# FFN input phase: when the last sub-product of the first pass is evicted, how fast operands are prepared, and how the queued conv, gate and y-sum work is paced

A Trainium2 kernel in Tile, reviewed for correctness before it was run.

## The reference

~~~python
import jax, jax.numpy as jnp
from jax import lax
import numpy as np
D_MODEL = 1024
BATCH = 1
SEQ = 1024
DEPTH = 1
DEC_BATCH = 1
DEC_SEQ = 64
PAST_LEN = 512
CHUNK = 64
RET_HEADS = 4
RET_DK = 128
RET_DV = 128
GLA_HEADS = 4
GLA_DK = 64
GLA_DV = 128
GLA_RANK = 16
GLA_TAU = 16.0
D_FF = 2816
CONV_W = 3
ROPE_BASE = 10000.0
EPS = 1e-6
RET_W = RET_HEADS * RET_DV
GLA_W = GLA_HEADS * GLA_DV
MIX_W = RET_W + GLA_W
IN_WIDTHS = (RET_HEADS * RET_DK, RET_HEADS * RET_DK, RET_W, RET_W,
             GLA_HEADS * GLA_DK, GLA_HEADS * GLA_DK, GLA_W, GLA_W, GLA_RANK)
D_IN = sum(IN_WIDTHS)
kernel_name = "hybrid_retention_gla_convffn_stream_step"
def _rmsnorm(x, g):
    xf = x.astype(jnp.float32)
    y = xf * lax.rsqrt(jnp.mean(xf * xf, axis=-1, keepdims=True) + EPS)
    return (y * g.astype(jnp.float32)).astype(x.dtype)
def _split_in(z):
    outs, off = [], 0
    for w in IN_WIDTHS:
        outs.append(z[..., off:off + w])
        off += w
    return outs
def _heads(t, h):
    b, T, w = t.shape
    return t.reshape(b, T, h, w // h).transpose(0, 2, 1, 3)
def _merge(t):
    b, h, T, d = t.shape
    return t.transpose(0, 2, 1, 3).reshape(b, T, h * d)
def _rotary(t, pos):
    d = t.shape[-1]
    inv = ROPE_BASE ** (-jnp.arange(0, d, 2, dtype=jnp.float32) / d)
    ang = pos.astype(jnp.float32)[:, None] * inv[None, :]
    cos, sin = jnp.cos(ang), jnp.sin(ang)
    t1, t2 = t[..., : d // 2], t[..., d // 2:]
    return jnp.concatenate([t1 * cos - t2 * sin, t1 * sin + t2 * cos], axis=-1)
def _to_chunks(t, L):
    b, h, T, d = t.shape
    return t.reshape(b, h, T // L, L, d).transpose(2, 0, 1, 3, 4)
def _from_chunks(t):
    n, b, h, L, d = t.shape
    return t.transpose(1, 2, 0, 3, 4).reshape(b, h, n * L, d)
def _head_groupnorm(o):
    mu = jnp.mean(o, axis=-1, keepdims=True)
    var = jnp.mean(jnp.square(o - mu), axis=-1, keepdims=True)
    return (o - mu) * lax.rsqrt(var + EPS)
def _head_rms(o):
    return o * lax.rsqrt(jnp.mean(o * o, axis=-1, keepdims=True) + EPS)
def _retention(q, k, v, r0):
    T = q.shape[2]
    L = min(CHUNK, T)
    log_g = jnp.log1p(-jnp.power(2.0, -5.0 - jnp.arange(RET_HEADS, dtype=jnp.float32)))
    idx = jnp.arange(L, dtype=jnp.float32)
    diff = idx[:, None] - idx[None, :]
    causal = diff >= 0
    dmat = jnp.where(causal, jnp.exp(log_g[:, None, None] * jnp.where(causal, diff, 0.0)), 0.0)
    xi = jnp.exp(log_g[:, None] * (idx + 1.0))[:, :, None]
    zeta = jnp.exp(log_g[:, None] * (L - 1.0 - idx))[:, :, None]
    g_L = jnp.exp(log_g * L)[:, None, None]
    def step(r, qkv):
        qc, kc, vc = qkv
        s = jnp.einsum('bhid,bhjd->bhij', qc, kc) * dmat
        o = jnp.einsum('bhij,bhje->bhie', s, vc) + jnp.einsum('bhid,bhde->bhie', qc, r) * xi
        r = g_L * r + jnp.einsum('bhjd,bhje->bhde', kc * zeta, vc)
        return r, o
    r, o = lax.scan(step, r0, (_to_chunks(q, L), _to_chunks(k, L), _to_chunks(v, L)))
    return _from_chunks(o), r
def _gla(q, k, v, log_a, s0):
    T = q.shape[2]
    L = min(CHUNK, T)
    causal = jnp.tril(jnp.ones((L, L), dtype=bool))[None, None, :, :, None]
    def step(s, inp):
        qc, kc, vc, ac = inp
        b = jnp.cumsum(ac, axis=2)
        bL = b[:, :, -1:, :]
        inter = jnp.einsum('bhtd,bhde->bhte', qc * jnp.exp(b), s)
        rel = jnp.where(causal, b[:, :, :, None, :] - b[:, :, None, :, :], -jnp.inf)
        att = jnp.einsum('bhtd,bhsd,bhtsd->bhts', qc, kc, jnp.exp(rel))
        o = inter + jnp.einsum('bhts,bhse->bhte', att, vc)
        s = jnp.exp(bL[:, :, 0, :])[..., None] * s + jnp.einsum('bhsd,bhse->bhde', kc * jnp.exp(bL - b), vc)
        return s, o
    s, o = lax.scan(step, s0, (_to_chunks(q, L), _to_chunks(k, L), _to_chunks(v, L), _to_chunks(log_a, L)))
    return _from_chunks(o), s
def _layer(x, c, pos0, r0, s0, conv0, w_ada, b_ada, g_norm_mix, w_in, w_a2, b_a2,
           g_ret_norm, g_gla_norm, w_out, g_norm_ffn, w_ffn_in, conv_w, conv_b, w_ffn_out):
    T = x.shape[1]
    dt = x.dtype
    f32 = jnp.float32
    mod = jnp.einsum('bd,de->be', jax.nn.silu(c), w_ada) + b_ada
    sh1, sc1, g1, sh2, sc2, g2 = jnp.split(mod[:, None, :], 6, axis=-1)
    h = _rmsnorm(x, g_norm_mix) * (1.0 + sc1) + sh1
    z = jnp.einsum('btd,de->bte', h, w_in).astype(f32)
    rq, rk, rv, rg, gq, gk, gv, gr, ga = _split_in(z)
    pos = pos0 + jnp.arange(T, dtype=jnp.int32)
    q_r = _rotary(_heads(rq, RET_HEADS), pos)
    k_r = _rotary(_heads(rk, RET_HEADS), pos) * (RET_DK ** -0.5)
    o_r, r_new = _retention(q_r, k_r, _heads(rv, RET_HEADS), r0.astype(f32))
    o_r = _merge(_head_groupnorm(o_r)) * g_ret_norm.astype(f32) * jax.nn.silu(rg)
    log_a = jax.nn.log_sigmoid(jnp.einsum('btr,re->bte', ga, w_a2.astype(f32)) + b_a2.astype(f32)) / GLA_TAU
    o_g, s_new = _gla(_heads(gq, GLA_HEADS) * (GLA_DK ** -0.5), _heads(gk, GLA_HEADS),
                      _heads(gv, GLA_HEADS), _heads(log_a, GLA_HEADS), s0.astype(f32))
    o_g = _merge(_head_rms(o_g)) * g_gla_norm.astype(f32) * jax.nn.silu(gr)
    mix = jnp.concatenate([o_r, o_g], axis=-1).astype(dt)
    x = x + g1 * jnp.einsum('bte,ed->btd', mix, w_out)
    h2 = _rmsnorm(x, g_norm_ffn) * (1.0 + sc2) + sh2
    a, up = jnp.split(jnp.einsum('btd,df->btf', h2, w_ffn_in), 2, axis=-1)
    buf = jnp.concatenate([conv0.astype(a.dtype), a], axis=1)
    conv = conv_b + conv_w[0] * buf[:, 0:T]
    for j in range(1, CONV_W):
        conv = conv + conv_w[j] * buf[:, j:j + T]
    y = jax.nn.silu(conv) * up
    x = x + g2 * jnp.einsum('btf,fd->btd', y, w_ffn_out)
    return x, r_new.astype(r0.dtype), s_new.astype(s0.dtype), buf[:, T:]
def setup_inputs(seed: int = 0) -> dict:
    key = jax.random.key(seed)
    ks = jax.random.split(key, 24)
    n = jax.random.normal
    f = jnp.float32
    return {
        "x_prompt": n(ks[0], (BATCH, SEQ, D_MODEL), f),
        "x_sample": n(ks[1], (DEC_BATCH, DEC_SEQ, D_MODEL), f),
        "c_prompt": n(ks[2], (BATCH, D_MODEL), f),
        "c_sample": n(ks[3], (DEC_BATCH, D_MODEL), f),
        "state_ret": 0.5 * n(ks[4], (DEPTH, DEC_BATCH, RET_HEADS, RET_DK, RET_DV), f),
        "state_gla": 0.5 * n(ks[5], (DEPTH, DEC_BATCH, GLA_HEADS, GLA_DK, GLA_DV), f),
        "cache_ffn_conv": n(ks[6], (DEPTH, DEC_BATCH, CONV_W - 1, D_FF), f),
        "w_ada": 0.3 * D_MODEL ** -0.5 * n(ks[7], (DEPTH, D_MODEL, 6 * D_MODEL), f),
        "b_ada": 0.02 * n(ks[8], (DEPTH, 6 * D_MODEL), f),
        "g_norm_mix": 1.0 + 0.05 * n(ks[9], (DEPTH, D_MODEL), f),
        "w_in": D_MODEL ** -0.5 * n(ks[10], (DEPTH, D_MODEL, D_IN), f),
        "w_a2": GLA_RANK ** -0.5 * n(ks[11], (DEPTH, GLA_RANK, GLA_HEADS * GLA_DK), f),
        "b_a2": 0.1 * n(ks[12], (DEPTH, GLA_HEADS * GLA_DK), f),
        "g_ret_norm": 1.0 + 0.05 * n(ks[13], (DEPTH, RET_W), f),
        "g_gla_norm": 1.0 + 0.05 * n(ks[14], (DEPTH, GLA_W), f),
        "w_out": MIX_W ** -0.5 * n(ks[15], (DEPTH, MIX_W, D_MODEL), f),
        "g_norm_ffn": 1.0 + 0.05 * n(ks[16], (DEPTH, D_MODEL), f),
        "w_ffn_in": D_MODEL ** -0.5 * n(ks[17], (DEPTH, D_MODEL, 2 * D_FF), f),
        "conv_w": 0.5 * n(ks[18], (DEPTH, CONV_W, D_FF), f),
        "conv_b": 0.02 * n(ks[19], (DEPTH, D_FF), f),
        "w_ffn_out": D_FF ** -0.5 * n(ks[20], (DEPTH, D_FF, D_MODEL), f),
        "g_final": 1.0 + 0.05 * n(ks[21], (D_MODEL,), f),
    }
def reference(x_prompt, x_sample, c_prompt, c_sample, state_ret, state_gla, cache_ffn_conv,
              w_ada, b_ada, g_norm_mix, w_in, w_a2, b_a2, g_ret_norm, g_gla_norm, w_out,
              g_norm_ffn, w_ffn_in, conv_w, conv_b, w_ffn_out, g_final):
    bp = x_prompt.shape[0]
    xp, xs = x_prompt, x_sample
    rp_l, sp_l, cp_l, rs_l, ss_l, cs_l = [], [], [], [], [], []
    for l in range(DEPTH):
        params = (w_ada[l], b_ada[l], g_norm_mix[l], w_in[l], w_a2[l], b_a2[l], g_ret_norm[l],
                  g_gla_norm[l], w_out[l], g_norm_ffn[l], w_ffn_in[l], conv_w[l], conv_b[l], w_ffn_out[l])
        r0p = jnp.zeros((bp, RET_HEADS, RET_DK, RET_DV), x_prompt.dtype)
        s0p = jnp.zeros((bp, GLA_HEADS, GLA_DK, GLA_DV), x_prompt.dtype)
        c0p = jnp.zeros((bp, CONV_W - 1, D_FF), x_prompt.dtype)
        xp, rp, sp, cp = _layer(xp, c_prompt, 0, r0p, s0p, c0p, *params)
        xs, rs, ss, cs = _layer(xs, c_sample, PAST_LEN, state_ret[l], state_gla[l], cache_ffn_conv[l], *params)
        rp_l.append(rp); sp_l.append(sp); cp_l.append(cp)
        rs_l.append(rs); ss_l.append(ss); cs_l.append(cs)
    y_prompt = _rmsnorm(xp, g_final)
    y_sample = _rmsnorm(xs, g_final)
    return (y_prompt, y_sample, jnp.stack(rp_l), jnp.stack(sp_l), jnp.stack(cp_l),
            jnp.stack(rs_l), jnp.stack(ss_l), jnp.stack(cs_l))
_drawn_inputs = setup_inputs
def setup_inputs(seed=0):
    import zlib
    import numpy as np
    out = dict(_drawn_inputs(seed))
    spreads = {}
    factors = {'state_gla': 5.733,
     'cache_ffn_conv': 5.81,
     'g_ret_norm': 8.0,
     'g_gla_norm': 8.0,
     'conv_b': 34.574}
    for name, (base, spread) in spreads.items():
        noise = np.random.default_rng([zlib.crc32(name.encode()), seed]).standard_normal(out[name].shape)
        drawn = base * np.exp(spread * noise) if base else spread * noise
        out[name] = __import__('jax').numpy.asarray(drawn.astype(out[name].dtype))
    for name, factor in factors.items():
        out[name] = (out[name] * factor).astype(out[name].dtype)
    return out
~~~

## The kernel before

This version passed the check below.

Parts that the change does not touch are left out, as marked.

~~~python
from contextlib import ExitStack
from functools import partial
from types import SimpleNamespace
import numpy as np
import concourse.bass as bass
import concourse.tile as tile
from concourse import mybir
from concourse.masks import make_identity
from concourse._compat import with_exitstack
F32 = mybir.dt.float32
F32R = mybir.dt.float32r
I32 = mybir.dt.int32
AF = mybir.ActivationFunctionType
ALU = mybir.AluOpType
PSUM = bass.MemoryType.PSUM
P = 128
D = 1024
KD = D // P
SEQ = 1024
SMP = 64
CW = 384
NC3 = 3
WID = (384, 384, 320)
FF = 2816
NF = FF // P
EPS = 1e-6
RH = 4
DK = 128
GTAU = 16.0
PAST = 512
ROPE_BASE = 10000.0
LEVELS = (64, 32, 16, 8, 4, 2, 1)
C_RQ, C_RK, C_RV, C_RG, C_GQ, C_GK, C_GV, C_GR, C_GA = (
    0, 512, 1024, 1536, 2048, 2304, 2560, 3072, 3584)
LOG_G = [float(np.log1p(-(2.0 ** (-5.0 - h)))) for h in range(RH)]
LOW_WAIT = 1.0
NORM_STEP = 1.5
PIECE_STEP = 1.0
PIECE_STEP_RET = 0.5
KK_ON_VECTOR = (1, 3, 5)
H_AHEAD = 3
WA_BUFS = 4
WH_BUFS = 2
WL_BUFS = 2
QBD_BUFS = 3
LEVELS_AHEAD = 2
OUT_AHEAD = 0
LEVEL_STEP = 0.3
OUT_STEP = 1.0
RET_STEP = 0.8
RET_WAIT = 0.3
PIECE_WAIT = 5.0
DMA_LATE = 0.6
VEC_AT = 9.0
NORM1_AT = 2
SLACK = 0
LOADS_AT = 9.0
RET_TAIL = 1.0
GLA_TAIL = 2.0
VECTOR_LIMIT = 1.0
SCALAR_LIMIT = 2.0
LEVEL_LIMIT = 1.0
OUT_LIMIT = 1.0
LEVEL_LATE = 0.3
TABLE_LOAD = 1.3
DECAYS_FIRST = 3
class Engine:
# ... lines 68 to 70 left out
    def __getattr__(self, name):
        call = getattr(self.eng, name)
        def emit(*args, **kw):
            out = kw["out"] if "out" in kw else args[0]
            n = int(np.prod(out.shape[1:]))
            self.busy = max(self.busy, self.flow.t) + self.fixed + n / self.rate
            return call(*args, **kw)
        return emit
    def after(self, *others):
        self.busy = max([self.busy] + [e.busy + 0.1 for e in others])
    def behind(self):
        return self.busy - self.flow.t
class Flow:
# ... lines 84 to 104 left out
    def until(self, cond):
        it = 0
        while not cond():
            it += 1
            assert it < 2000
            self.t = max(self.t, min(s[1] for s in self.side if not s[3]))
            self.tick()
    def drain(self, *ss):
        self.until(lambda: all(s[2] for s in ss))
class Order:
# ... lines 115 to 122 left out
    def emit(self):
        for o in reversed(self.ops):
            o.rank += o.cost
            for d in o.deps:
                d.rank = max(d.rank, o.rank + o.late)
        left = list(self.ops)
        def start(o):
            t = max([self.t[o.eng], o.at] + [d.end + o.late for d in o.deps])
            if o.get:
                got, n = self.got[o.get[0]], self.bufs[o.get[0]]
                if len(got) >= n:
                    t = max(t, self.freed[o.get[0], got[-n]] + 0.1)
            return t
        def ready(o):
# ... lines 137 to 142 left out
        while left:
            can = [(start(o), o) for o in left if ready(o)]
            t, o = min(can, key=lambda c: c[0])
            if o.eng != "SP":
                t, o = max(((u, p) for u, p in can if p.eng == o.eng and u <= t + self.slack),
                           key=lambda c: c[1].rank)
            left.remove(o)
# ... lines 150 to 163 left out
):
# ... lines 165 to 167 left out
    T = nc.tensor
    V = Engine(flow, nc.vector, 960.0, 0.08)
    S = Engine(flow, nc.scalar, 1200.0, 0.09)
    G = Engine(flow, nc.gpsimd, 470.0, 0.09)
    const = ctx.enter_context(tc.tile_pool(name="const", bufs=1))
    act_ctx, early_ctx, psum_ctx = ExitStack(), ExitStack(), ExitStack()
    wp = ctx.enter_context(tc.tile_pool(name="wp", bufs=3))
    actp = act_ctx.enter_context(tc.tile_pool(name="actp", bufs=48, side="right"))
    small = early_ctx.enter_context(tc.tile_pool(name="small", bufs=4))
    mxg = early_ctx.enter_context(tc.tile_pool(name="mxg", bufs=12))
    ps_mm = psum_ctx.enter_context(tc.tile_pool(name="ps_mm", bufs=3, space=PSUM))
    ps_sc = psum_ctx.enter_context(tc.tile_pool(name="ps_sc", bufs=2, space=PSUM))
    ps_o = psum_ctx.enter_context(tc.tile_pool(name="ps_o", bufs=2, space=PSUM))
    ps_st = psum_ctx.enter_context(tc.tile_pool(name="ps_st", bufs=1, space=PSUM))
    def bank(pool=ps_mm, tag="mm"):
        return pool.tile([P, 512], F32, tag=tag, name=tag)
    ident = const.tile([P, P], F32, name="ident")
    make_identity(nc, ident)
    ones = const.tile([P, 1], F32, name="ones")
# ... lines 187 to 189 left out
    def mm(out, lhsT, rhs, start, stop, more=False):
        T.matmul(out, lhsT, rhs, start=start, stop=stop, skip_group_check=more)
        n = int(np.prod(rhs.shape[1:]))
        flow.t += max(n / 2400 + 0.0025, 0.108) if rhs.dtype == F32R else max(n / 600, 0.213)
    def tr(out, in_, n=P):
        T.transpose(out=out, in_=in_, identity=ident[0:n, 0:n])
# ... lines 196 to 207 left out
    def ring_load(src, nk, ncol):
        assert ring_free()
        raw = wp.tile([P, nk, ncol], F32, tag="raw", name="raw", bufs=3)
# ... lines 211 to 223 left out
    def split_unit():
# ... lines 225 to 227 left out
        hi = wp.tile([P, nk, ncol], F32R, tag="hi", name="hi", bufs=3)
        lo = wp.tile([P, nk, ncol], F32R, tag="lo", name="lo", bufs=3)
# ... lines 230 to 261 left out
    def act_pair():
        return (actp.tile([P, CW], F32R, tag="act", name="act_hi"),
                actp.tile([P, CW], F32R, tag="act", name="act_lo"))
    smallp = [small]
    def rsqrt_steps(v, n, tag, out, w=P):
        ii = smallp[0].tile([P, n], I32, tag=tag + "i", name=tag + "i", bufs=2)[0:w]
# ... lines 268 to 270 left out
        jj = smallp[0].tile([P, n], I32, tag=tag + "j", name=tag + "j", bufs=2)[0:w]
# ... lines 272 to 274 left out
        for it in range(3):
            V.busy += 0.36
            yield
            a = smallp[0].tile([P, n], F32, tag=f"{tag}a", name=tag + "a", bufs=2)[0:w]
# ... lines 279 to 282 left out
            r2 = smallp[0].tile([P, n], F32, tag=f"{tag}r", name=tag + "r", bufs=3)[0:w]
# ... lines 284 to 291 left out
    cr = const.tile([16, P], F32, name="cr")
# ... lines 293 to 295 left out
    qkp = attn_ctx.enter_context(tc.tile_pool(name="qkp", bufs=3, reuse_waits="tile"))
    head_ctx = ExitStack()
    headp = head_ctx.enter_context(tc.tile_pool(name="headp", bufs=1, reuse_waits="tile"))
    xs = {}
    def load_x(t):
        xt = xs[t] = headp.tile([P, D], F32, tag="xs", name="xs", bufs=6)
# ... lines 302 to 307 left out
    def wa_load(which, q, half):
        wa = wt[which, q, half] = headp.tile([P, 4, 256], F32, tag="wa", name="wa", bufs=WA_BUFS)
# ... lines 310 to 314 left out
    v1r = const.tile([82, P], F32, name="v1r")
# ... lines 316 to 327 left out
    csil = const.tile([P, KD, 2], F32, name="csil")
# ... lines 329 to 332 left out
    v1 = const.tile([P, NV1], F32, name="v1")
    bp1 = const.tile([P, 48], F32, name="bp1")
    ghalf = const.tile([P, 4], F32, name="ghalf")
# ... lines 336 to 345 left out
    A1 = const.tile([P, KD, 2], F32, name="A1")
    B1 = const.tile([P, KD, 2], F32, name="B1")
    A2 = const.tile([P, KD, 2], F32, name="A2")
    B2 = const.tile([P, KD, 2], F32, name="B2")
    G1 = const.tile([P, KD, 2], F32, name="G1")
    G2 = const.tile([P, KD, 2], F32, name="G2")
# ... lines 352 to 364 left out
    def norm_sum(c, j):
        if c not in ssqs:
            ssqs[c] = small.tile([P, 3], F32, tag="ssq", name="ssq", bufs=3)
        junk = qkp.tile([P, D], mybir.dt.bfloat16, tag="gt", name="junk", bufs=2)
        S.activation(out=junk, in_=xs[c * 3 + j], func=AF.Square, accum_out=ssqs[c][:, j:j + 1])
    def norm_steps(c):
        vv = small.tile([P, 3], F32, tag="vv", name="vv", bufs=3)
# ... lines 372 to 383 left out
    c4 = const.tile([P, KD, 4], F32R, name="c4")
    S.copy(out=c4[:, :, 0:2], in_=csil)
    V.tensor_tensor(out=c4[:, :, 2:4], in0=csil, in1=c4[:, :, 0:2].bitcast(F32), op=ALU.subtract)
    fold = const.tile([4, 2], F32, name="fold")
    V.tensor_tensor(out=fold, in0=ident[0:4, 0:2], in1=ident[0:4, 2:4], op=ALU.add)
    def wa_hi(which, q, half):
        wa = wt[which, q, half]
        hi = headp.tile([P, 4, 256], F32R, tag="whi", name="whi", bufs=WH_BUFS)
        S.copy(out=hi, in_=wa)
        wt[which, q, half] = (hi, wa)
    def wa_lo(which, q, half):
        hi, wa = wt[which, q, half]
        lo = headp.tile([P, 4, 256], F32R, tag="wlo", name="wlo", bufs=WL_BUFS)
# ... lines 397 to 409 left out
    def mod_copy(which, q):
        sr = wt[which, q, "r"] = headp.tile([4, 256], F32, tag="rows", name="rows", bufs=1)
# ... lines 412 to 435 left out
    def mod_piece(which, dst, q, loads):
        accs = [attn.tile([P, 512], F32, tag=f"acc{j}", name=f"acc{j}", bufs=1) for j in range(2)]
        for kk in range(0, KD, 2):
# ... lines 439 to 441 left out
            for i in range(2):
                for j in range(2):
                    while V.behind() > VECTOR_LIMIT or S.behind() > SCALAR_LIMIT:
                        yield 0.3
                    if j and phase[0] == "ret":
# ... lines 447 to 449 left out
                        else:
                            pr = qkp.tile([P, 512], F32, tag="gt", name="prod", bufs=2)
# ... lines 452 to 461 left out
        sums = small.tile([P, 4, 2], F32, tag="msum", name="msum", bufs=2)
# ... lines 463 to 496 left out
    M_ORDER = ((0, 1, 2, 3, 4, 5, 6, 7), (5, 6, 7, 4, 3, 2, 1, 0), (2, 1, 0, 3, 4, 5, 6, 7))
# ... lines 498 to 500 left out
    class Slots:
# ... lines 502 to 504 left out
        def get(self):
            flow.until(lambda: self.n < self.bufs)
            self.n += 1
            return self.pool.tile(self.shape, F32, tag=self.tag, name=self.tag, bufs=self.bufs)
# ... lines 509 to 516 left out
    def h_mod(c, k, eng):
        pt = hw[c, k]
        hf = hw[c, k] = headp.tile([P, CW], F32, tag="hf", name="hf", bufs=2)
# ... lines 520 to 571 left out
    def gate_gla(m):
        def f(c, w, ps):
            gt = qkp.tile([P, CW], F32, tag="gt", name="gt", bufs=2)
            S.activation(out=gt[:, 0:w], in_=ps[:, 0:w], func=AF.Tanh, scale=0.5)
            mt = mix[c][4 + m]
            if mt is None:
                mt = mix[c][4 + m] = mxg.tile([P, CW], F32, tag="mx", name="mix", bufs=12)
# ... lines 579 to 595 left out
    def enter_gla():
        head_ctx.close()
        attn = attn_ctx.enter_context(tc.tile_pool(name="attn", bufs=3, reuse_waits="tile"))
        glap = gla_ctx.enter_context(tc.tile_pool(name="glap", bufs=3, reuse_waits="tile"))
        rga = glap.tile([P, KD, 16], F32, tag="rga", name="rga", bufs=1)
        nc.sync.dma_start(out=rga, in_=w_in[0, :, C_GA:C_GA + 16].rearrange("(k p) c -> p k c", p=P))
        wa2 = glap.tile([32, 256], F32, name="wa2", bufs=1)
        for i in range(2):
            nc.sync.dma_start(out=wa2[16 * i:16 * i + 16, :], in_=w_a2[0])
        tmask = glap.tile([P, 128 + 64 * len(LEVELS)], I32, name="tmask", bufs=1)
        nc.sync.dma_start(out=tmask, in_=t_mask)
        wga = glap.tile([P, KD, 32], F32R, tag="wga", name="wga", bufs=1)
# ... lines 608 to 611 left out
    SC, SH = 1, 0
    LOADS = (('u', 0), ('u', 1), (SH, 0), (SC, 1), ('u', 2), (SH, 1), (SC, 2), (SH, 2), ('x', 0),
             ('x', 1), (SC, 3), ('x', 2), (SH, 3))
    MOD = {SC: A1, SH: B1}
# ... lines 616 to 728 left out
    att = glap.tile([P, 3, 2, P], F32, name="att", bufs=1)
    G.memset(att, 0.0)
    qbd, sbd = [], []
    for i in range(QBD_BUFS):
        z = glap.tile([P, 3, 2, 64], F32, name=f"qbd{i}", bufs=1)
        G.memset(z, 0.0)
        qbd.append(z)
    for i in range(3):
        z = glap.tile([P, 2, P], F32, name=f"sbd{i}", bufs=1)
# ... lines 738 to 760 left out
    def decays():
        es, bs, due = [], [], []
        for p in range(2):
            for c in range(NC3):
# ... lines 765 to 767 left out
                e = attn.tile([P, CW], F32, tag=("t1", "t2")[p], name="e", bufs=3)
                b = glap.tile([P, CW], F32, tag="b", name="b", bufs=6)
                S.activation(out=e[:, 0:w], in_=px[:, 0:w], func=AF.Abs, bias=vec("ba2", p))
                V.tensor_scalar(out=b[:, 0:w], in0=px[:, 0:w], scalar1=vec("ba2", p), scalar2=0.0,
                                op0=ALU.add, op1=ALU.min)
                es.append(e)
                bs.append(b)
# ... lines 775 to 800 left out
    def gla(p, c0):
# ... lines 802 to 811 left out
        def pre1(c, o):
            b = bt[p][c]
            b3 = b.rearrange("p (j t) -> p j t", t=P)
            if o == "qe":
                qe = live[c, "qe"] = attn.tile([P, CW], F32, tag="qe", name="qe", bufs=2)
                S.activation(out=qe, in_=b, func=AF.Exp, scale=1.0 / GTAU)
                eL = live[c, "eL"] = small.tile([P, 3], F32, tag="eL", name="eL", bufs=2)
                S.activation(out=eL, in_=b3[:, :, P - 1], func=AF.Exp, scale=1.0 / GTAU)
            elif o == "kh":
                kh = live[c, "kh"] = attn.tile([P, CW], F32, tag="t1", name="kh", bufs=3)
# ... lines 822 to 825 left out
            elif isinstance(o, int):
                cc = LEVELS[o]
                bv = b.rearrange("p (n t) -> p n t", t=2 * cc)
                dd = live[c, "d", o] = attn.tile([P, CW], F32, tag="t1", name="dd", bufs=3)
# ... lines 830 to 837 left out
        def pre2(c, o):
# ... lines 839 to 847 left out
            elif isinstance(o, int):
                cc = LEVELS[o]
                dd = live.pop((c, "d", o))
                kk = attn.tile([P, CW], F32, tag="t2", name="kk", bufs=3)
# ... lines 852 to 864 left out
        def fin(c, o):
# ... lines 866 to 877 left out
            elif o == "kh":
# ... lines 879 to 882 left out
                khT = live[c, "khT"] = attn.tile([P, CW], F32, tag="kT", name="khT", bufs=2)
# ... lines 884 to 898 left out
            elif o != "qe":
                j = o[1]
                if j == 0:
                    live[c, "on"] = (ons.get(),
                                     small.tile([P, 6], F32, tag="gss", name="gss", bufs=2))
# ... lines 904 to 927 left out
                for hd in range(2):
                    junk = small.tile([P, P], mybir.dt.bfloat16, tag="junk", name="junk", bufs=2)
# ... lines 930 to 944 left out
        for c, o in ops:
            goal = len(pres)
            if (c, o) in pres:
                goal = min(goal, pres.index((c, o)) + LEVELS_AHEAD + 1)
            elif c < NC3 - 1:
                goal = pres.index((c + 1, "diag")) + OUT_AHEAD
            while at <= goal and at <= len(pres):
                if at < len(pres):
                    pc, po = pres[at]
                    while len(bt[p]) <= pc or len(qk[p, "q"]) <= pc or len(qk[p, "k"]) <= pc:
                        yield 0.5
                    while max(G.behind(), S.behind()) > LEVEL_LIMIT:
                        yield 0.2
                    pre1(pc, po)
                if at:
                    pre2(*pres[at - 1])
                    due[pres[at - 1]] = max(V.busy, G.busy, S.busy)
                at += 1
                yield LEVEL_STEP
# ... lines 964 to 973 left out
    def gla_tail(p, c, on, ss):
        w = WID[c]
        ms = small.tile([P, 6], F32, tag="ms", name="ms", bufs=2)
# ... lines 977 to 982 left out
        for j in range(3):
            for hd in range(2):
                i = 2 * j + hd
                S.activation(out=on[:, j, hd, :], in_=on[:, j, hd, :], func=AF.Copy,
                             scale=rs[:, i:i + 1])
        yield max(S.behind(), 0.0) + GLA_TAIL
        for hd in range(2):
            pt = bank(ps_sc, "sc")
# ... lines 991 to 994 left out
            if mt is None:
                mt = mix[c][4 + m] = mxg.tile([P, CW], F32, tag="mx", name="mix", bufs=12)
# ... lines 997 to 1003 left out
    for c in range(NC3):
# ... lines 1005 to 1009 left out
        gt = glap.tile([32, CW], F32, tag="ga", name="ga", bufs=3)
# ... lines 1011 to 1028 left out
    retp = attn_ctx.enter_context(tc.tile_pool(name="retp", bufs=1, reuse_waits="tile"))
    tcos = retp.tile([P, SEQ + SMP], F32, name="tcos")
    tsin = retp.tile([P, SEQ + SMP], F32, name="tsin")
    tdec = retp.tile([P, RH, P], F32, name="tdec")
    txi = retp.tile([P, RH], F32, name="txi")
    tzeta = retp.tile([P, 2 * RH], F32, name="tzeta")
# ... lines 1035 to 1041 left out
    def ev_ret(hd, name):
        lst = qk[hd, "r" + name] = []
        slots = qs if name == "q" else ks
        def f(c, w, ps):
            s0 = c * CW
            t = slots.get()
            t1 = attn.tile([P, CW], F32, tag="t1", name="t1", bufs=3)
            t2 = attn.tile([P, CW], F32, tag="t2", name="t2", bufs=3)
# ... lines 1050 to 1059 left out
    def new_mix(c, m):
        mix[c][m] = retp.tile([P, CW], F32, tag="mx", name="mix", bufs=12)
        return mix[c][m]
    def gate_ret(m):
        def f(c, w, ps):
# ... lines 1065 to 1067 left out
            else:
                gt = qkp.tile([P, CW], F32, tag="gt", name="gate", bufs=2)
# ... lines 1070 to 1072 left out
    def ret(hd, c0, vo, last):
        g = LOG_G[hd]
        smp = small.tile([P, P], F32, tag="smp", name="smp", bufs=2)
        nc.sync.dma_start(out=smp, in_=state_ret[0, 0, hd])
        sst = None
        for c in range(NC3):
# ... lines 1079 to 1086 left out
            att = attn.tile([P, 3, P], F32, tag="qe", name="ratt", bufs=2)
# ... lines 1088 to 1093 left out
            kz = attn.tile([P, CW], F32, tag="kT", name="kz", bufs=2)
# ... lines 1095 to 1102 left out
            while len(vts.get(c0, ())) <= c:
                yield 0.5
            yield max(V.behind(), S.behind(), 0.0) + RET_WAIT
            v = vts[c0][c]
            on = rons.get()
            st = small.tile([P, 3, 6], F32, tag="bst", name="bst", bufs=2)
            mv = small.tile([P, 3, 2], F32, tag="bmv", name="bmv", bufs=2)
            for j in range(3):
# ... lines 1111 to 1120 left out
                ns = small.tile([P, P], F32, tag="state", name="rstate", bufs=3)
# ... lines 1122 to 1137 left out
                if j < 2:
                    yield max(V.behind() + RET_STEP, 1.0)
            qs.free()
            if last:
                vs.free()
            tails_.append(flow.start(ret_tail(hd, c, on, mv), 1.0))
    def ret_tail(hd, c, on, mv):
        w = WID[c]
        ve = small.tile([P, 3], F32, tag="ve", name="ve", bufs=2)
# ... lines 1147 to 1152 left out
        for j in range(3):
            V.tensor_scalar(out=on[:, j, :], in0=on[:, j, :], scalar1=mv[:, j, 0:1],
                            scalar2=rs[:, j:j + 1], op0=ALU.subtract, op1=ALU.mult)
        yield max(V.behind(), 0.0) + RET_TAIL
        pt = bank(ps_sc, "sc")
        for j in range(3):
# ... lines 1159 to 1213 left out
    HT = T2 // 2
    HQ = HT // 2
    KF = NF // 2
    scr = ctx.enter_context(tc.tile_pool(name="scr", bufs=1, space=bass.MemoryType.DRAM))
    d_x2 = scr.tile([P, KD, T2], F32, name="d_x2")
    d_y = [scr.tile([P, 7, 512], F32, name=f"d_y{i}") for i in range(KF)]
    YI = {1: 0, 7: 1, 2: 2, 3: 3, 5: 4, 6: 5, 4: 6}
    fw = ctx.enter_context(tc.tile_pool(name="fw", bufs=1, reuse_waits="tile"))
    smallp[0] = fw
    cw = fw.tile([P, 88], F32, name="cw", bufs=1)
    ch = fw.tile([P, 44], F32, name="ch", bufs=1)
    e01 = fw.tile([P, 2, NF], F32, name="e01", bufs=1)
    tails = fw.tile([P, 2, 2, NF], F32, name="tails", bufs=1)
    fold64 = fw.tile([P, SMP], F32, name="fold64", bufs=1)
    negG = fw.tile([P, KD], F32, name="negG", bufs=1)
    V.tensor_tensor(out=fold64, in0=ident[:, 0:SMP], in1=ident[:, SMP:P], op=ALU.add)
    ffn0, ffn1, out_ctx, psf = ExitStack(), ExitStack(), ExitStack(), ExitStack()
    ps2 = psf.enter_context(tc.tile_pool(name="ps2", bufs=2, space=PSUM, reuse_waits="tile"))
    spp = ctx.enter_context(tc.tile_pool(name="spp", bufs=3, reuse_waits="tile"))
    abp = ffn0.enter_context(tc.tile_pool(name="abp", bufs=1, reuse_waits="tile"))
    xap = ffn0.enter_context(tc.tile_pool(name="xap", bufs=1, reuse_waits="tile"))
    wo = out_ctx.enter_context(tc.tile_pool(name="wo", bufs=1, reuse_waits="tile"))
    def pair(tag):
        return ps2.tile([P, 2, 512], F32, tag=tag, name=tag, bufs=2)
    def ab_tile(tag):
        return abp.tile([P, 2 + T2], F32, tag=tag, name=tag, bufs={"ab0": 2, "ab": 3, "cv": 2}[tag])
# ... lines 1240 to 1246 left out
    hf = [ab_tile("ab" if k < 3 else "cv") if k < 3 or k > 5 else
          spp.tile([P, T2], F32, tag="sp", name="hf", bufs=3) for k in range(KD)]
    def parts(c):
        return ((0, WID[c], 0),) if c < 2 else ((0, 256, 0), (256, 320, 1))
    def load_x(n):
        c, m = divmod(n, KD)
        m = M_ORDER[c][m]
        xt = wo.tile([P, 3, P], F32, tag="xr", name="xr", bufs=4)
# ... lines 1255 to 1262 left out
    X = {}
    def operand(p, half_k, half_t, pool, a=0, b=HT):
        if p not in X:
            X[p] = pool.tile([P, 2, 4, HT], F32R, name=f"X{p}", bufs=1)
# ... lines 1267 to 1277 left out
    def norm_root(c, sqs):
        pn = pair("dA") if c < 2 else pair("dX")
        vv = fw.tile([P, 3], F32, tag="vv", name="vv", bufs=2)
# ... lines 1281 to 1309 left out
    ORD_IN = (1, 6, 5, 2, 7, 3, 4)
    FIRST = [(0, 1), (1, 1), (0, 2), (0, 3), (0, 5), (0, 6), (0, 7), (0, 4)]
    steps = list(FIRST)
    steps += [(1, p) for p in ORD_IN[1:]]
    steps += [(q, p) for q in range(2, NF) for p in ORD_IN]
    raws, sums, combos, freed = {}, {}, {}, set()
    nload, ncomb = [0], [0]
    def raw_load():
        q, n = divmod(nload[0], 2)
        nload[0] += 1
        t = raws[q, n] = wp.tile([P, KD, P], F32, tag="raw", name="raw", bufs=3)
# ... lines 1321 to 1325 left out
    def combo_slot(shape):
        tag = ("hi", "lo")[ncomb[0] % 2]
        ncomb[0] += 1
        return wp.tile(shape, F32R, tag=tag, name=tag, bufs=3)
    def need_in(q, n):
# ... lines 1331 to 1334 left out
        if n == 1:
            s = sums[q, 1] = fw.tile([P, 4, P], F32, tag="ws", name="ws", bufs=2)
# ... lines 1337 to 1369 left out
    prepped = set()
    n_prep = [0]
    def prep_to(n):
        cost = 0.0
        while n_prep[0] < min(len(steps), n):
            cost += prep_in(*steps[n_prep[0]])
            n_prep[0] += 1
        return cost
    n2 = []
    xr = [load_x(0), load_x(1)]
    for c in range(NC3):
        w = WID[c]
        sqs = wo.tile([P, CW], F32, tag="sqs", name="sqs", bufs=2)
        if w < CW:
            G.memset(sqs[:, w:CW], 0.0)
        for n, m in enumerate(M_ORDER[c]):
# ... lines 1386 to 1405 left out
            else:
                sq = wo.tile([P, CW], F32, tag="sq", name="sq", bufs=2)
# ... lines 1408 to 1424 left out
            if c == 2 and n == 6:
                prep_to(2)
                need_in(0, 1)
        if c < 2:
# ... lines 1429 to 1433 left out
    xbp = ffn1.enter_context(tc.tile_pool(name="xbp", bufs=1, side="right", reuse_waits="tile"))
    def cwv(j, f):
        return cw[:, j * NF + f:j * NF + f + 1]
    abt, cvt, held, done_ = {}, {}, {}, {}
    aux, last_d, now = [], [-1], [0]
    small_lo = []
    def dst(q, n, half):
        o = 2 if q % 2 == 0 else 0
        return abt[q, n][:, o + half * HT:o + half * HT + HT]
    def view(ap):
        return ap.rearrange("p (b t) -> p b t", b=2)
    def conv(q, n):
        f = q // 2 + KF * n
        ab = abt[q, n]
        def first():
            cv = cvt[q // 2, n] = ab_tile("cv")
            G.tensor_copy(out=tails[:, 0, :, f], in_=ab[:, SEQ:SEQ + 2])
            G.tensor_copy(out=tails[:, 1, :, f], in_=ab[:, T2:T2 + 2])
            S.activation(out=cv[:, 0:T2], in_=ab[:, 0:T2], func=AF.Identity, scale=cwv(0, f),
                         bias=cw[:, 66 + f:67 + f])
        def tap(j):
            cv = cvt[q // 2, n]
            V.scalar_tensor_tensor(out=cv[:, 0:T2], in0=ab[:, j:T2 + j], scalar=cwv(j, f),
                                   in1=cv[:, 0:T2], op0=ALU.mult, op1=ALU.add)
        def finish():
            cv = cvt[q // 2, n]
            a0, a1 = ab[:, SEQ + 2:SEQ + 3], ab[:, SEQ + 3:SEQ + 4]
            o0, o1 = cv[:, SEQ:SEQ + 1], cv[:, SEQ + 1:SEQ + 2]
            S.activation(out=o0, in_=a0, func=AF.Identity, scale=cwv(2, f), bias=e01[:, 0, f:f + 1])
            S.activation(out=o1, in_=a0, func=AF.Identity, scale=cwv(1, f), bias=e01[:, 1, f:f + 1])
            S.activation(out=o1, in_=a1, func=AF.Identity, scale=cwv(2, f), bias=o1)
            S.activation(out=cv[:, 0:T2], in_=cv[:, 0:T2], func=AF.Silu)
        aux.extend([("A", first, 0.0), ("D", partial(tap, 1), 1.3), ("D", partial(tap, 2), 1.3),
                    ("A", finish, 0.0)])
    def gate(q, n):
        f = q // 2 + KF * n
        def fn():
            cv = cvt[q // 2, n]
            V.tensor_tensor(out=cv[:, 0:T2], in0=cv[:, 0:T2], in1=abt[q, n][:, 0:T2], op=ALU.mult)
        def hi():
            S.copy(out=spart(f)[:, 0:SMP], in_=cvt[q // 2, n][:, SEQ:T2])
        def lo():
            V.tensor_tensor(out=spart(f)[:, SMP:P], in0=cvt[q // 2, n][:, SEQ:T2],
                            in1=spart(f)[:, 0:SMP].bitcast(F32), op=ALU.subtract)
        aux.extend([("D", fn, 1.3), ("A", hi, 0.0)])
        small_lo.append(lo)
    def y_sums(q):
        i = q // 2
        u0, u1 = abt[q, 0], abt[q, 1]
        b11, b12 = (cvt[i, 0][:, h * 512:h * 512 + 512] for h in range(2))
        b21, b22 = (cvt[i, 1][:, h * 512:h * 512 + 512] for h in range(2))
        def one():
            while small_lo:
                small_lo.pop(0)()
            sub(u0[:, 0:512], b12, b11)
            sub(b12, b22, b12)
            nc.gpsimd.dma_start(out=d_y[i][:, 0:2], in_=cvt[i, 0][:, 0:1024]
                                .rearrange("p (n t) -> p n t", n=2))
        def two():
            sub(u0[:, 512:1024], b22, u0[:, 0:512])
            nc.gpsimd.dma_start(out=d_y[i][:, 4:6], in_=u0[:, 0:1024]
                                .rearrange("p (n t) -> p n t", n=2))
            sub(u1[:, 0:512], u0[:, 512:1024], b21)
            nc.gpsimd.dma_start(out=d_y[i][:, 2:4], in_=cvt[i, 1][:, 0:1024]
                                .rearrange("p (n t) -> p n t", n=2))
            nc.gpsimd.dma_start(out=d_y[i][:, 6], in_=u1[:, 0:512])
        aux.extend([("D", one, 1.4), ("D", two, 1.4)])
    def run_aux(budget):
        while aux:
            kind, fn, cost = aux[0]
            if kind == "A" and last_d[0] == now[0] or kind == "D" and budget < cost:
                break
            aux.pop(0)
            fn()
            if kind == "D":
                budget -= cost
                last_d[0] = now[0]
    GROUP = {1: "A", 2: "A", 6: "B", 7: "B", 5: "C", 3: "C", 4: "D"}
    def product(q, p, k0=0, k1=4):
        grp = GROUP[p] if (q, p) != (0, 3) else "E"
        first = p in (1, 6, 5, 4) or grp == "E"
        if first and k0 == 0:
            held[q, grp] = pair("dA" if grp == "A" else "dX")
        o = held[q, grp]
        t, x = combos[q, p], X[p]
        for k in range(k0, k1):
            for a, b in ((0, 0), (0, 1), (1, 0)):
                for c in range(2):
                    mm(o[:, c, 0:HQ], t[:, a, k, :], x[:, b, k, c * HQ:(c + 1) * HQ],
                       first and k == 0 and a + b == 0, k == 3 and a == 1, not first)
    def evict_in(q, p):
        if p == 1:
            for n in range(2):
                abt[q, n] = ab_tile("ab" if q % 2 else "ab0")
                if q % 2 == 0:
                    G.memset(abt[q, n][:, 0:2], 0.0)
        have = done_.setdefault(q, set())
        have.add(p)
        o = held[q, GROUP[p] if (q, p) != (0, 3) else "E"][:, :, 0:HQ]
        cost = 0.75
        if p == 1:
            S.copy(out=view(dst(q, 0, 0)), in_=o)
            cost = 0.0
        elif p == 6:
            if 3 in have:
# ... lines 1539 to 1579 left out
    def cached_taps():
        et = fw.tile([P, NF], F32, name="et", bufs=1)
# ... lines 1582 to 1590 left out
    LA = 5
    edge = 2 * CW - HT
    def strip(p, i):
        if p not in X:
            X[p] = xbp.tile([P, 2, 4, HT], F32R, name=f"X{p}", bufs=1)
# ... lines 1596 to 1598 left out
            sum_b(4, i, 0, HT)
        half_k, half_t = {5: (0, 0), 3: (1, 1), 6: (1, 1), 7: (0, 1), 4: (1, 0)}[p]
        cut(X[p][:, 0, i], X[p][:, 1, i], hf[4 * half_k + i][:, half_t * HT:half_t * HT + HT])
    prep_to(3)
    product(0, 1)
    pn, rstd = norm_root(2, sqs)
    evict_in(0, 1)
    need_in(0, 2)
    product(1, 1)
    norm_spread(pn, rstd)
    for i in range(4):
        norm_tile(2, 4 + i, pn)
        strip(3, i)
    product(0, 2)
    prep_to(4)
    product(0, 3)
    for i in range(4):
        norm_tile(2, i, pn)
        sum_b(1, i, edge, HT)
        strip(5, i)
        sum_b(3, i, edge, HT, G)
        if i == 0:
            prep_to(5)
    evict_in(0, 3)
    product(0, 5)
    turn_vectors()
    for i in range(4):
        strip(6, i)
        if i == 0:
            prep_to(6)
    evict_in(0, 5)
    product(0, 6)
    for i in range(4):
        strip(7, i)
        if i == 0:
            prep_to(7)
    evict_in(0, 6)
    product(0, 7)
    for i in range(4):
        strip(4, i)
        if i == 0:
            prep_to(8)
    product(0, 4)
    sp = [spp.tile([P, 8, P], F32R, tag="sp", name="sp", bufs=3) for _ in range(3)]
    evict_in(0, 7)
    prep_to(11)
    def spart(f):
        return sp[f // 8][:, f % 8, :]
    cached_taps()
    V.tensor_scalar(out=negG, in0=G2[:, :, 0], scalar1=-1.0, scalar2=None, op0=ALU.mult)
    osteps = [("M", 1, i) for i in range(KF)]
    PAIRS = [(i, min(2, KF - i)) for i in range(0, KF, 2)]
    for p in (2, 4):
        osteps += [("A", p, u, i, n) for u in range(2) for i, n in PAIRS]
    osteps += [("M", 6, i) for i in range(KF)]
    osteps += [("A", 3, 0, i, n) for i, n in PAIRS]
    osteps += [("M", 7, i) for i in range(KF)]
    osteps += [("A", 3, 1, i, n) for i, n in PAIRS]
    osteps += [("A", 5, 0, i, n) for i, n in PAIRS]
    QUADS = [(0, 4), (4, 4), (8, 3)]
    osteps += [("B", 5, m, i, n) for m in (2, 3) for i, n in QUADS]
    oc, oy, early = {}, {}, {}
    def early_load(i):
        t = early[i] = wp.tile([P, 2, 512], F32, tag="raw", name="raw", bufs=3)
        nc.sync.dma_start(out=t[:, 0], in_=w_ffn_out[0, i * P:(i + 1) * P, 0:512])
        nc.sync.dma_start(out=t[:, 1], in_=d_y[i][:, YI[1]])
    def main_slots(n):
        c = oc[n] = wp.tile([P, 2, 512], F32R, tag="hi", name="hi", bufs=3)
        y = oy[n] = wp.tile([P, 2, 512], F32R, tag="lo", name="lo", bufs=3)
        return c, y
    def early_prep(i):
        c, y = main_slots(i)
        cut(c[:, 0], c[:, 1], early[i][:, 0])
        cut(y[:, 0], y[:, 1], early[i][:, 1])
    n_early = [0, 0]
    for s, (q, p) in enumerate(steps):
        now[0] = s
        if s < len(FIRST) - 1:
            continue
        cost = prep_to(s + 1 + LA)
        while n_early[0] < 3 and n_prep[0] == len(steps) and s >= len(steps) - 6:
            early_load(n_early[0])
            n_early[0] += 1
        if s >= len(FIRST):
            product(q, p)
        if n_early[1] < n_early[0] and s >= len(steps) - 5 + 2 * n_early[1]:
            early_prep(n_early[1])
            n_early[1] += 1
        if (q, p) == (1, 6):
            cost += evict_in(1, 1)
        cost += evict_in(q, p)
        run_aux(2.9 - cost)
        flow.tick()
    assert n_early == [3, 3]
    psf.close()
    def close_ffn():
        ffn1.close()
        ffn0.close()
    pal = ctx.enter_context(tc.tile_pool(name="pal", bufs=3, space=PSUM, reuse_waits="tile"))
    psm = ctx.enter_context(tc.tile_pool(name="psm", bufs=1, space=PSUM, reuse_waits="tile"))
    pmn = ctx.enter_context(tc.tile_pool(name="pmn", bufs=4, space=PSUM, reuse_waits="tile"))
    mn = [pmn.tile([P, 512], F32, tag="mn", name="mn", bufs=4) for _ in range(4)]
    def alt():
        return pal.tile([P, 512], F32, tag="al", name="al", bufs=3)
    def sm():
        return psm.tile([P, 512], F32, tag="sm", name="sm", bufs=1)
    while aux:
        now[0] += 1
        run_aux(100.0)
    close_ffn()
    fo = ctx.enter_context(tc.tile_pool(name="fo", bufs=1, reuse_waits="tile"))
    ftag = {"rw": 4, "ry": 3, "rb": 3}
    def ft(tag, shape=(P, 512)):
        return fo.tile(list(shape), F32, tag=tag, name=tag, bufs=ftag[tag])
    C2 = fo.tile([P, KF, 512], F32, name="C2", bufs=1)
    gbc = fo.tile([P, D], F32, name="gbc", bufs=1)
    C1 = fo.tile([P, KF, 512], F32, name="C1", bufs=1)
    x3s = fo.tile([P, KD, SMP], F32, name="x3s", bufs=1)
    x3 = [[fo.tile([P, 512], F32, name=f"x3_{k}_{h_}", bufs=1) for h_ in range(2)]
          for k in range(KD)]
    def wrow(i, hk, c0, n):
        return w_ffn_out[0, (hk * KF + i) * P:(hk * KF + i + 1) * P, c0:c0 + n]
    def wpair(i, n, hk, c0):
        r0 = (hk * KF + i) * P
        return w_ffn_out[0, r0:r0 + n * P, c0:c0 + 256].rearrange("(k p) c -> p k c", p=P)
    def ld_w(src, n=None):
        t = ft("rw") if n is None else ft("rw", (P, 2, 256))
        nc.sync.dma_start(out=t if n is None else t[:, 0:n], in_=src)
        return t
    rw, ry, rb = {}, {}, {}
    o_load, o_prep = [3], [3]
    b_order = [(p, i) for p in (2, 4, 3, 5) for i in range(KF)]
    b_load, b_prep, b_free = [0], [0], [0]
    bal = {}
    def load_out(n):
        st = osteps[n]
        kind, p = st[:2]
# ... lines 1736 to 1750 left out
    def load_to(n):
        while o_load[0] < min(len(osteps), n):
            load_out(o_load[0])
            o_load[0] += 1
# ... lines 1755 to 1765 left out
    def prep_out(n):
# ... lines 1767 to 1774 left out
        elif kind == "A":
            u, i, k = st[2:]
            c = oc[n] = wp.tile([P, 2, 2, 256], F32R, tag="hi", name="hi", bufs=3)
# ... lines 1778 to 1780 left out
            elif p == 4:
                t, v = rw.pop(n)
                w = t[:, 0:k]
                a = oy[n] = wp.tile([P, 2, 2, 256], F32R, tag="lo", name="lo", bufs=3)
# ... lines 1785 to 1790 left out
        else:
            m, i, k = st[2:]
            c = oc[n] = wp.tile([P, 2, 4, P], F32R, tag="hi", name="hi", bufs=3)
# ... lines 1794 to 1799 left out
    def prep_b():
        n = b_prep[0]
        if n >= len(b_order) or n >= b_free[0] + KF:
            return False
        while b_load[0] < min(len(b_order), n + 3):
            load_b()
        t = bal[b_order[n]] = fo.tile([P, 2, 512], F32R, tag="ba", name="ba", bufs=KF)
# ... lines 1807 to 1828 left out
    def finish(pts, w, nj, ssq, dst_of):
        vv = fw.tile([P, 4], F32, tag="vv4", name="vv4", bufs=2)[0:w, 0:nj]
# ... lines 1831 to 1834 left out
        for j in range(nj):
            yt = wp.tile([P, D], F32, tag="raw", name="yt", bufs=3)
# ... lines 1837 to 1842 left out
    def square(pt, ssq):
        junk = fo.tile([P, 512], mybir.dt.bfloat16, tag="junk", name="junk", bufs=2)
# ... lines 1845 to 1848 left out
    def final_sample(srs):
# ... lines 1850 to 1859 left out
        ssq = fw.tile([P, 4, 2], F32, tag="ssq", name="ssq", bufs=2)
# ... lines 1861 to 1869 left out
    def final_first():
        for g in range(2):
            ssq = fw.tile([P, 4, 2], F32, tag="ssq", name="ssq", bufs=2)
# ... lines 1873 to 1885 left out
    def caches():
        for s, dst_ in ((0, o_cache_p), (1, o_cache_s)):
            pc = alt()
            tr(pc[0:2 * NF, 0:P], tails[:, s, :, :].rearrange("p j f -> p (j f)"))
            cs = fw.tile([2 * NF, P], F32, tag="cs", name="cs", bufs=1)
# ... lines 1891 to 1899 left out
    tsq = fw.tile([P, 4, 2], F32, name="tsq", bufs=1)
# ... lines 1901 to 1909 left out
    def late_gain(j):
        yt = wp.tile([P, D], F32, tag="raw" if j < 3 else "lo", name="yt", bufs=3)
# ... lines 1912 to 1915 left out
    for n, st in enumerate(osteps):
# ... lines 1917 to 1928 left out
        if n == KF + 26:
            nc.sync.dma_start(out=gbc, in_=g_final[None, :].to_broadcast([P, D]))
        while o_prep[0] < min(len(osteps), n + 3):
            prep_out(o_prep[0])
            o_prep[0] += 1
# ... lines 1934 to 1971 left out
        elif kind == "A":
# ... lines 1973 to 1997 left out
            if i + k == KF:
# ... lines 1999 to 2008 left out
                if u and p in (2, 4):
                    sr = fw.tile([P, 512], F32, tag="ws", name="sr", bufs=2)
# ... lines 2011 to 2040 left out
    for j in range(4):
        late_turn(j, 1, pmn.tile([P, 512], F32, tag="mn", name="mn", bufs=4))
    vv = fw.tile([P, 4], F32, tag="vv4", name="vv4", bufs=2)
# ... lines 2044 to 2080 left out
_INS = ["x_prompt", "x_sample", "c_prompt", "c_sample", "state_ret", "state_gla",
        "cache_ffn_conv", "w_ada", "b_ada", "g_norm_mix", "w_in", "w_a2", "b_a2", "g_ret_norm",
        "g_gla_norm", "w_out", "g_norm_ffn", "w_ffn_in", "conv_w", "conv_b", "w_ffn_out", "g_final"]
_TAB = ["t_cos", "t_sin", "t_dec", "t_xi", "t_zeta", "t_mask"]
_OUTS = [(1, 1024, 1024), (1, 64, 1024), (1, 1, 4, 128, 128), (1, 1, 4, 64, 128), (1, 1, 2, 2816),
         (1, 1, 4, 128, 128), (1, 1, 4, 64, 128), (1, 1, 2, 2816)]
def kernel(**inputs):
# ... lines 2088 to 2092 left out
    for name in _INS + _TAB:
        a = np.ascontiguousarray(inputs[name] if name in _INS else tabs[name])
        arrays[f"in_{name}_dram"] = a
        args.append(nc.dram_tensor(f"in_{name}_dram", a.shape, mybir.dt.from_np(a.dtype),
                                   kind="ExternalInput").ap())
    for i, shape in enumerate(_OUTS):
        args.append(nc.dram_tensor(f"out_{i}_dram", shape, F32, kind="ExternalOutput").ap())
# ... lines 2100 to 2104 left out
~~~

## The change

The change moves the eviction of the last sub-product of pass 0, and the first piece of queued convolution work, ahead of the main step loop. Operand preparation before the loop is cut from eleven steps to nine, and the loop then catches up by at most two steps per trip. The early trips get a guaranteed vector budget so that the convolution keeps moving during the catch-up. `y_sums` now looks up its conv tiles when it runs, so it no longer depends on how far the queue has advanced when it is enqueued.

~~~diff
--- before.py
+++ after.py
@@ -1479,18 +1479,20 @@
         small_lo.append(lo)
     def y_sums(q):
         i = q // 2
         u0, u1 = abt[q, 0], abt[q, 1]
-        b11, b12 = (cvt[i, 0][:, h * 512:h * 512 + 512] for h in range(2))
-        b21, b22 = (cvt[i, 1][:, h * 512:h * 512 + 512] for h in range(2))
+        def blocks():
+            return [cvt[i, n][:, h * 512:h * 512 + 512] for n in range(2) for h in range(2)]
         def one():
+            b11, b12, _, b22 = blocks()
             while small_lo:
                 small_lo.pop(0)()
             sub(u0[:, 0:512], b12, b11)
             sub(b12, b22, b12)
             nc.gpsimd.dma_start(out=d_y[i][:, 0:2], in_=cvt[i, 0][:, 0:1024]
                                 .rearrange("p (n t) -> p n t", n=2))
         def two():
+            _, _, b21, b22 = blocks()
             sub(u0[:, 512:1024], b22, u0[:, 0:512])
             nc.gpsimd.dma_start(out=d_y[i][:, 4:6], in_=u0[:, 0:1024]
                                 .rearrange("p (n t) -> p n t", n=2))
             sub(u1[:, 0:512], u0[:, 512:1024], b21)
@@ -1640,12 +1642,15 @@
             prep_to(8)
     product(0, 4)
     sp = [spp.tile([P, 8, P], F32R, tag="sp", name="sp", bufs=3) for _ in range(3)]
     evict_in(0, 7)
-    prep_to(11)
+    prep_to(9)
+    evict_in(0, 4)
     def spart(f):
         return sp[f // 8][:, f % 8, :]
     cached_taps()
+    now[0] = len(FIRST) - 1
+    run_aux(1.4)
     V.tensor_scalar(out=negG, in0=G2[:, :, 0], scalar1=-1.0, scalar2=None, op0=ALU.mult)
     osteps = [("M", 1, i) for i in range(KF)]
     PAIRS = [(i, min(2, KF - i)) for i in range(0, KF, 2)]
     for p in (2, 4):
@@ -1672,23 +1677,22 @@
         cut(y[:, 0], y[:, 1], early[i][:, 1])
     n_early = [0, 0]
     for s, (q, p) in enumerate(steps):
         now[0] = s
-        if s < len(FIRST) - 1:
+        if s < len(FIRST):
             continue
-        cost = prep_to(s + 1 + LA)
+        cost = prep_to(min(n_prep[0] + 2, s + 1 + LA))
         while n_early[0] < 3 and n_prep[0] == len(steps) and s >= len(steps) - 6:
             early_load(n_early[0])
             n_early[0] += 1
-        if s >= len(FIRST):
-            product(q, p)
+        product(q, p)
         if n_early[1] < n_early[0] and s >= len(steps) - 5 + 2 * n_early[1]:
             early_prep(n_early[1])
             n_early[1] += 1
         if (q, p) == (1, 6):
             cost += evict_in(1, 1)
         cost += evict_in(q, p)
-        run_aux(2.9 - cost)
+        run_aux(max(2.9 - cost, 1.4 if s < 2 * len(FIRST) else 0.0))
         flow.tick()
     assert n_early == [3, 3]
     psf.close()
     def close_ffn():
~~~

## The check

The check is the build for the chip, then a run in the instruction-level simulator with its race detector on. The run must end, and the outputs must be finite and agree with the reference within bounds. The ways it can end:

A. it passes
B. a data race: two accesses to the same memory (SBUF, PSUM or DRAM) that nothing orders, a PSUM bank conflict among them
C. a semaphore race: a wait that different increments can meet, or an increment or clear that is not ordered with a wait and can change what the wait sees
D. deadlock or hang: instructions wait on each other for ever, whether the build finds the cycle, the simulator stops, or the run times out
E. NaN or inf turns up in an output or on the way
F. wrong values: finite, but they differ from the reference by more than the check allows
G. a read of memory that was never written or still holds another tile's data, or an access out of bounds
H. the build refuses the kernel: no space, an operand or instruction that the hardware rules do not allow, or a check of the builder such as low-precision accumulation
I. the chip stops the program with an error

## The review, before the run

The change adds no tile, pool or arithmetic. It changes emission order, and one lookup becomes lazy. The questions are therefore whether operands exist in time, whether each slot's old tile has its last access emitted before reuse, and whether the FIFO `aux` still runs in a legal order.

**Operands for `product`.** `steps[8]` is `(1, 6)`, and `prep_to(9)` prepares indices 0 to 8. The first loop product therefore has its combo. `prep_to(min(n_prep[0] + 2, s + 1 + LA))` gives 11, 13, 15, 17 and 18 for s = 8 to 12, then s+6. Preparation always leads the product and settles to the old rate.

**Combo slots.** `hi` and `lo` have three buffers each and alternate. Index 8 displaces index 2, and index s+5 displaces s-1, whose product is already emitted. The order of preparations, and so of raw loads, is unchanged.

**Loop skip.** Step 7 is now skipped, and `evict_in(0, 4)` is called once before the loop. No eviction is lost or doubled.

**PSUM.** `dX` has two slots. Before `product(1, 6)`, both `evict_in(0, 7)` and `evict_in(0, 4)` have been emitted. Groups B and C of pass 1 therefore reuse banks whose readers come earlier. Tile orders these accesses.

**Names and inputs.** `evict_in(0, 4)` runs before `def spart`, but the closures `hi` and `lo` of `gate`, which use `spart`, run later. `finish` reads `e01`, and `cached_taps()` precedes `run_aux(1.4)`.

**Queue progress at the smallest budget of 1.4.**
- Before the loop: `first` and tap 1 of conv(0,0).
- s=8: tap 2. `finish` is kind A and stops because `last_d[0] == now[0]`.
- s=9: `finish`, then `first` and tap 1 of conv(0,1).
- s=10: tap 2.
- s=11: `finish`.

Both convs of pass 0 are thus emitted before s=14, where `evict_in(2, 1)` first writes the next two `ab0` tiles with `G.memset`. The two-buffer tag has no cycle.

**`cv` slots (2).** The `hf` tiles holding them have their last reads in `strip(4, i)`, before `product(0, 4)`. The cvt tiles of pair 1 start in conv(2, n), behind `y_sums(1)` in the same FIFO.

**`ab` slots (3).** `abt[3, 1]`, whose `ab_tile` call is at s=21, needs an `abt[1, n]` slot. If the gates enter at s=13, the minimum pace runs one gate at 13, the next at 14 and `one` at 15. `1.4 < 1.4` is false, so `one` is admitted. `two` follows under the ordinary budget, well before s=21.

**`small_lo`.** It is filled at enqueue time and drained in `one`. A backlog reaching the gates of pass 3 would make `one` call their `lo` too early. That takes more than a dozen steps of delay, and the budget floor makes the early steps faster.

**Lazy lookup.** `blocks()` returns `cvt[i,0]` h0, h1, then `cvt[i,1]` h0, h1. This matches `b11, b12, _, b22` and `_, _, b21, b22`. The keys use `i`, so a later pair cannot be picked up. Reads, in-place subtractions and the four `d_y` stores keep their order.

**End of loop.** At s = len-6, `n_prep` equals `len(steps)`, so three early loads occur. Early preps fall at len-5, len-3 and len-1, and the assertion `n_early == [3, 3]` holds. Leftover `aux` is still drained before `close_ffn()`.

**Numerics.** The operations and operands are identical. A budget floor of 0 instead of a negative value changes nothing, because every D cost is positive.

The least trusted place is the pacing of `aux` against slot reuse in steps 8 to 21, since part of `evict_in` is not shown. A fault there would most likely be a slot deadlock or a stale `lo`. The counts above leave several steps of margin.

A 91%, B 1%, C 1%, D 3%, E 0.5%, F 1.5%, G 1%, H 0.5%, I 0.5%

Forecast: A

## The result

The version passed the check. It also gave the right result on a Trainium2 chip.

## An earlier try

An earlier version of this change deadlocked:

~~~text
DeadlockException: Deadlock detected!
Tile ab0_8245 (needed by I-8246, InstMemset from kernel.py::77) is waiting for a slot of tag 'ab0' (without tag= or offset=, a tile's tag is its name) of pool 'abp' (bufs=2); all of that tag's slots are held by ab0_7684, ab0_7686.
Tile raw_8262 (needed by I-8263, InstDMACopy from kernel.py::1322) is waiting for a slot of tag 'raw' (without tag= or offset=, a tile's tag is its name) of pool 'wp' (bufs=3); all of that tag's slots are held by raw_8058, raw_8089, raw_8218.
If the tiles on a line above must be live at the same time, raise bufs= for their tag or give some of them another tag.
  line 2102, in kernel: with tile.TileContext(nc) as tc:
~~~

From that version to this one:

~~~diff
--- before.py
+++ after.py
@@ -1642,18 +1642,20 @@
             prep_to(8)
     product(0, 4)
     sp = [spp.tile([P, 8, P], F32R, tag="sp", name="sp", bufs=3) for _ in range(3)]
     evict_in(0, 7)
     prep_to(9)
     evict_in(0, 4)
     def spart(f):
         return sp[f // 8][:, f % 8, :]
     cached_taps()
+    now[0] = len(FIRST) - 1
+    run_aux(1.4)
     V.tensor_scalar(out=negG, in0=G2[:, :, 0], scalar1=-1.0, scalar2=None, op0=ALU.mult)
     osteps = [("M", 1, i) for i in range(KF)]
     PAIRS = [(i, min(2, KF - i)) for i in range(0, KF, 2)]
     for p in (2, 4):
         osteps += [("A", p, u, i, n) for u in range(2) for i, n in PAIRS]
     osteps += [("M", 6, i) for i in range(KF)]
     osteps += [("A", 3, 0, i, n) for i, n in PAIRS]
     osteps += [("M", 7, i) for i in range(KF)]
     osteps += [("A", 3, 1, i, n) for i, n in PAIRS]
@@ -1683,19 +1685,19 @@
             early_load(n_early[0])
             n_early[0] += 1
         product(q, p)
         if n_early[1] < n_early[0] and s >= len(steps) - 5 + 2 * n_early[1]:
             early_prep(n_early[1])
             n_early[1] += 1
         if (q, p) == (1, 6):
             cost += evict_in(1, 1)
         cost += evict_in(q, p)
-        run_aux(2.9 - cost)
+        run_aux(max(2.9 - cost, 1.4 if s < 2 * len(FIRST) else 0.0))
         flow.tick()
     assert n_early == [3, 3]
     psf.close()
     def close_ffn():
         ffn1.close()
         ffn0.close()
     pal = ctx.enter_context(tc.tile_pool(name="pal", bufs=3, space=PSUM, reuse_waits="tile"))
     psm = ctx.enter_context(tc.tile_pool(name="psm", bufs=1, space=PSUM, reuse_waits="tile"))
     pmn = ctx.enter_context(tc.tile_pool(name="pmn", bufs=4, space=PSUM, reuse_waits="tile"))
~~~

## Why

**What decided it.** The earlier try and this version differ in two places only: the pre-loop `run_aux(1.4)` with its `now[0]`, and the floor in `run_aux(max(2.9 - cost, 1.4 if s < 2 * len(FIRST) else 0.0))`. The earlier try already had the lazy `blocks()`, `prep_to(9)` and the moved `evict_in(0, 4)`, and it deadlocked at build. So the pacing of `aux` separates the two results.

**The `ab0` slots.** `ab_tile("ab0")` has two buffers, and each even pass takes two tiles in `evict_in(q, 1)`. Their readers include `first`, `tap` and `finish` of `conv`, which are emitted only when `run_aux` reaches them. After pass 0, the next request is `G.memset(abt[q, n][:, 0:2], 0.0)` in `evict_in(2, 1)` at s=14, and within a trip it comes before `run_aux`.

With a budget of only 1.4 per call, one tap runs per call:
- Pre-loop: `first` and tap 1 of conv(0,0).
- s=8: tap 2.
- s=9: `finish`, then `first` and tap 1 of conv(0,1).
- s=10: tap 2.
- s=11: `finish`.

The readers of both pass-0 tiles thus precede the s=14 memset in code order, with trips 12 and 13 to spare. This supposes that the left-out part of `evict_in` queues conv(0,0) and conv(0,1) by the pre-loop `evict_in(0, 4)`.

**The slip.** Cutting `prep_to(11)` to `prep_to(9)` moves preparation into the loop, and skipping step 7 drops that trip's `run_aux` call. `n_prep` goes 9, 11, 13, 15, 17 over s=8 to 11, so each of these trips prepares two steps. Under plain `2.9 - cost`, `evict_in` starts from `cost = 0.75` and changes it for some sub-products. Where the eviction is charged 0.75 and two preparations cost more than 0.85, no tap of 1.3 fits. The conv then slides past the next even pass's memset.

The report fits this. The waiter is a memset on `ab0`, both slots are held by two earlier tiles, and a `raw` load is stuck as well. In code order the holders come first, then the waiter, and at least one reader that must free the holders comes after the waiter or depends on it. The exact trip is not printed, nor why the scheduler could not bring those readers forward.

**Operands.** `prep_to(9)` covers index 8, the first loop product. Afterwards `n_prep` stays above `s`, and from s=11 it equals the old `s + 1 + LA`, capped at `len(steps)`. A pre-loop count of 8 with no preparation before `product` would have lacked the combo (not run).

**PSUM.** `evict_in(0, 7)` and `evict_in(0, 4)` are both emitted before `product(1, 6)` asks for a `dX` pair. The skip is now `s < len(FIRST)`, so step 7 is evicted exactly once.

**`blocks()`.** `y_sums` used to look up `cvt[i, n]` when it was queued, which fails if `first` has not yet run. The lookup now happens inside `one` and `two`, behind the conv in the same FIFO. At the counted pace `cvt[0, 1]` exists by s=9, so the old lookup might have worked too (not run).

**`small_lo`.** `one` drains everything queued so far. It is correct only if the next pair's gates are not queued before this `one` runs. The passing values show the order held.

**Not settled.** The pre-loop call and the floor were not run apart. By the count, the floor alone would finish conv(0,1) at s=12, still before s=14. The costs returned by `prep_in` are not shown, so the starved trips are inferred.

## On a chip

The deadlock is settled when the kernel is built, so the chip adds nothing to that question. A simulator pass does not measure real engine timing. PSUM bank overlap, which the Trainium skill's page "PSUM — Partial Sum Buffer" says raises an error instead of stalling, is among the races that the check looks for. Here the result states that the chip run was also right; whether the new pacing is faster is shown by nothing.

## The review in hindsight

The forecast was right, and one step decided it: "Queue progress at the smallest budget of 1.4". It counted `first`, the taps and `finish` call by call, used `last_d[0] == now[0]` correctly, and set the end at s=11 against the `G.memset` of s=14. That is the resource on which the earlier try deadlocked. It also named the pacing of `aux` against slot reuse as the least trusted place, with "a slot deadlock or a stale `lo`" as the likely form.

There are two soft spots. "`two` follows under the ordinary budget, well before s=21" was asserted without a count, although the floor ends at s=16 and the preparation cost is not printed. The "more than a dozen steps" of delay for `small_lo` was likewise not derived.

The review counted only with the floor in place. It did not say that the doubled preparations of s=8 to 11 are why a plain `2.9 - cost` could starve the queue.

## What to carry to other kernels

When work is drawn from a queue under a budget, moving other costs into the same trips can delay the queue, and with it the last readers that free tile slots. Count call by call, at the smallest budget, when the last reader of each old tile is emitted. Compare that with the first write of the tile that needs its slot. A guaranteed minimum per trip, if it is at least the cost of the largest queued item, makes this count independent of the other costs charged to the trip.
